# A change to a kernel

A Trainium2 kernel in raw Bass. Each change is traced through the code before it is run; then its result is given, and at the end why.

## The inputs

From the reference program:

~~~python
D_MODEL = 1024
BATCH = 1
SEQ = 256
DEPTH = 2
PLE_DIM = 256
N_NORMS = 6
EPS = 1e-6
D_RNN = 1024
N_RNN_BLOCKS = 16
RNN_BLOCK = D_RNN // N_RNN_BLOCKS
CONV_WIDTH = 4
LRU_C = 8.0
N_DIFF_HEADS = 8
DIFF_HEAD_DIM = 64
DIFF_V_DIM = 2 * DIFF_HEAD_DIM
D_QK = N_DIFF_HEADS * 2 * DIFF_HEAD_DIM
D_ATTN = N_DIFF_HEADS * DIFF_V_DIM
ROPE_THETA = 10000.0
Q_BLOCK = 128
D_FF = 3584
N_EXPERTS = 8
TOP_K = 2
N_DENSE_LAYERS = (DEPTH + 1) // 2
N_MOE_LAYERS = DEPTH // 2
D_IN = 2 * D_RNN + 2 * D_QK + D_ATTN + 2 * D_MODEL
SPLIT_POINTS = (D_RNN, 2 * D_RNN, 2 * D_RNN + D_QK, 2 * D_RNN + 2 * D_QK,
                2 * D_RNN + 2 * D_QK + D_ATTN, 2 * D_RNN + 2 * D_QK + D_ATTN + D_MODEL)
kernel_name = 'hybrid_rglru_diffattn_moe_block'
~~~

The reference program's inputs, by name, type and shape:

~~~text
x: float32 [1, 256, 1024]
p: float32 [2, 1, 256, 256]
positions: int32 [1, 256]
norm_g: float32 [2, 6, 1024]
w_in: float32 [2, 1024, 7168]
conv_w: float32 [2, 4, 1024]
conv_b: float32 [2, 1024]
lru_wa: float32 [2, 16, 64, 64]
lru_ba: float32 [2, 1024]
lru_wx: float32 [2, 16, 64, 64]
lru_bx: float32 [2, 1024]
lru_lam: float32 [2, 1024]
diff_lambda: float32 [2, 4, 64]
subln_g: float32 [2, 128]
w_proj_a: float32 [2, 1024, 1024]
w_proj_b: float32 [2, 1024, 1024]
w_out: float32 [2, 1024, 1024]
ffn_w_gate: float32 [1, 1024, 3584]
ffn_w_up: float32 [1, 1024, 3584]
ffn_w_down: float32 [1, 3584, 1024]
router_w: float32 [1, 1024, 8]
moe_w_gate: float32 [1, 8, 1024, 3584]
moe_w_up: float32 [1, 8, 1024, 3584]
moe_w_down: float32 [1, 8, 3584, 1024]
ple_w_proj: float32 [2, 256, 1024]
ple_w_gate: float32 [2, 1024, 1024]
~~~

## The kernel

This version passes the check below. Parts that the changes do not touch are left out, as marked.

~~~python
import math
from contextlib import ExitStack
import numpy as np
import concourse.bass as bass
from concourse import mybir
ALU = mybir.AluOpType
ACT = mybir.ActivationFunctionType
AX = mybir.AxisListType
F32 = mybir.dt.float32
F32R = mybir.dt.float32r
I32 = mybir.dt.int32
P = 128
D = 1024
SEQ = 256
DEPTH = 2
KT = D // P
# ... lines 17 to 25 left out
EXPERTS = 8
NEG = -1e30
TOKENS = P
MAX_EXTRA = 3
MAX_JOBS = EXPERTS + MAX_EXTRA
CH = 2048
RAW = 6
# ... lines 33 to 36 left out
FFN = 42
PP0 = MIX
FFN0 = PP0 + 1
GATE0 = FFN0 + FFN
BASE = (0, GATE0 + 4)
PLEP1 = BASE[1] + MIX
MOE0 = PLEP1 + 1
# ... lines 44 to 53 left out
SLOTS = MAX_JOBS * TOKENS
# ... lines 55 to 57 left out
def bass_hybrid_rglru_diffattn_moe(nc, x, p, positions, norm_g, w_in, conv_w, conv_b, lru_wa, lru_ba, lru_wx,
# ... lines 59 to 62 left out
    with ctx:
# ... lines 64 to 83 left out
        MASK = keep("MASK", [P, SEQ])
# ... lines 85 to 88 left out
        SPLAM = keep("SPLAM", [P, DEPTH * KT])
        GSUB = keep("GSUB", [P, DEPTH])
# ... lines 91 to 112 left out
        HHL = at("HHL", a0, [P, 2, KT, SEQ], F32R)
        HH, HL = HHL[:, 0], HHL[:, 1]
        o_rin = a0 + 16 * KB
        a1 = beside(o_rin, HELD)
        RIN = at("RIN", o_rin, [P, KT, SEQ + 3])
        o_bd = o_rin + 8 * KB + LANE
        BD = at("BD", o_bd, [P, 2, KT, P])
# ... lines 120 to 135 left out
        Q = at("Q", o_q, [P, KT, SEQ])
        K = at("K", o_q + 8 * KB, [P, KT, SEQ])
        SGB = at("SGB", o_q + 8 * KB, [P, BLK, D])
        V = at("V", o_q + 16 * KB, [P, BLK, D])
        o_sga = o_q + 24 * KB
        SGA = at("SGA", o_sga, [P, BLK, D])
# ... lines 142 to 161 left out
        ZG = (at("ZG0", o_q + 4 * KB, [P, D]), at("ZG1", a1 + 60 * KB, [P, D]), at("ZG2", o_q + 12 * KB, [P, D]),
              at("ZG3", o_q + 4 * KB, [P, D]), at("ZG4", a0 + 52 * KB, [P, D]), at("ZG5", o_q + 12 * KB, [P, D]))
        ZGB = {2: at("ZGB2", o_q + 16 * KB, [P, D]), 5: at("ZGB5", o_sga, [P, D])}
# ... lines 165 to 190 left out
        WNOW = at("WNOW", o_l + 160, [P, 1])
# ... lines 192 to 197 left out
        PLACE = at("PLACE", o_l + 512, [P, 5, BLK, EXPERTS])
# ... lines 199 to 213 left out
        BZ, DZ, RZ, BX, DX, RC = range(6)
        LAST = STAT[:, 20:21]
        HALVED = STAT[:, 21:23]
        h_rows = nc.dram_tensor("h_rows", (SEQ, D), F32, kind="Internal").ap()
        y_rows = nc.dram_tensor("y_rows", (SLOTS + 1, D), F32, kind="Internal").ap()
        lists = nc.dram_tensor("lists", (SLOTS + TOKENS, 2), F32, kind="Internal").ap()
        B = [ctx.enter_context(nc.psum_tensor(f"bank{i}", [P, 512], F32)) for i in range(8)]
        def sem(name):
            return ctx.enter_context(nc.semaphore(name))
        s_w = [sem(f"s_w{i}") for i in range(RAW)]
        s_hi = sem("s_hi")
        s_lo = sem("s_lo")
        s_pe = sem("s_pe")
# ... lines 227 to 235 left out
        s_bdz = sem("s_bdz")
# ... lines 237 to 240 left out
        s_dc = sem("s_dc")
# ... lines 242 to 290 left out
        s_z = sem("s_z")
# ... lines 292 to 294 left out
        s_zb = sem("s_zb")
# ... lines 296 to 303 left out
        s_hf = sem("s_hf")
        s_hh = sem("s_hh")
        s_hl = sem("s_hl")
# ... lines 307 to 334 left out
        m_yd = sem("m_yd")
        s_pc = sem("s_pc")
        m_lz = sem("m_lz")
# ... lines 338 to 372 left out
        def straight(bank):
            return bank[:, :].rearrange("p (n a) -> p a n", a=2)
        def by_halves(row):
            return row.rearrange("p (a n) -> p a n", a=2)
# ... lines 377 to 383 stand in the diff
            return 4 * n + 2 * b + h + 1
        def pcount(n, b, h):
# ... lines 386 to 393 stand in the diff
        ROOTS = (0, 4, 5)
        LG, RANK, O1, O2, W1, W2, RK, CNT, TMP = range(9)
# ... lines 396 to 404 left out
        PP_BANK = ((0, 4), (1, 5))
        PP_LAST = (5, 0)
# ... lines 407 to 410 left out
        def _(sp):
# ... lines 412 to 469 left out
            gate, up = rows(ffn_w_gate[0]), rows(ffn_w_up[0])
# ... lines 471 to 501 left out
        def _(pool):
# ... lines 503 to 552 left out
            def gates(layer):
                for kind, w in enumerate((lru_wa, lru_wx)):
                    pairs = w[layer].rearrange("(t h) c d -> h c t d", h=2)
                    for h in range(2):
                        pool.dma_start(BD[HD * h:HD * h + HD, kind, :, HD * h:HD * h + HD], pairs[h]).then_inc(s_bd, 16)
            angles()
            pool.wait_ge(s_bdz, 1)
            gates(0)
            def exchange(layer):
                for i in range(8):
# ... lines 563 to 567 left out
                        pool.wait_ge(s_qr, n - 3)
                    for q in range(4):
# ... lines 570 to 575 stand in the diff
            def power_x(m, b):
                pool.wait_ge(s_xb, 2 * m + b + 1)
                nc.gpsimd.tensor_tensor(stat(RC, b), stat(BX, b), MHALF[:, :], ALU.pow).then_inc(s_rc, 1)
            def gain_row(dst, layer, n, s):
                pool.dma_start(dst[:, :], norm_g[layer, n:n + 1].partition_broadcast(P)[:, 0, :]).then_inc(s, 16)
# ... lines 581 to 583 left out
            for b in range(BLK):
                power_z(0, b)
            for b in range(BLK):
                power_x(1, b)
            pool.wait_ge(f_l, FT // 2)
# ... lines 589 to 594 stand in the diff
                pool.wait_ge(s_zp, n)
                nc.gpsimd.tensor_tensor(dst, src, row, ALU.mult).then_inc(s_gz, 1)
            pool.wait_ge(s_g, 48)
            gained_rows(1, ZG[2][:, half(0)], Z[0][:, 0, half(0)], GROW[2][:, half(0)])
            power_z(2, 0)
            gained_rows(3, ZGB[2][:, half(0)], Z[0][:, 1, half(0)], GROW[2][:, half(0)])
# ... lines 601 to 620 stand in the diff
            gain_row(GROW[3], 1, 1, s_g)
            gain_row(HROW, 1, 2, s_gh)
# ... lines 623 to 654 left out
            def places():
# ... lines 656 to 670 left out
                late, rest_ = PLACE[:, 0, :, 0:2], PLACE[:, 0, :, 2:4]
# ... lines 672 to 715 left out
            with pool.Fori(0, jobs - 1) as j:
# ... lines 717 to 725 left out
                pool.dma_start(y_rows[bass.ds(TOKENS * j, TOKENS), :], Y[:, :]).then_inc(m_yd, 16)
            pool.wait_ge(m_gl, 2 * jobs)
            pool.sem_inc(m_row, 1)
            pool.wait_ge(m_yd, 16 * jobs + 16)
            pool.sem_inc(m_pass, 1)
            for b in range(BLK):
                for c, dst in enumerate((FACC, FTWO)):
                    pool.indirect_dma_start(dst[:, b, :], None, y_rows[:, :],
                                            bass.IndirectOffsetOnAxis(ap=RI[:, 1, b, c:c + 1], axis=0)).then_inc(m_f, 16)
            pool.wait_ge(m_f, 64)
            for b in range(BLK):
                for h in range(2):
                    f = FACC[:, b, half(h)]
# ... lines 739 to 745 stand in the diff
            def link(ins):
                chain[0] += 1
# ... lines 748 to 751 left out
            def load(dst, src, s):
                act.dma_start(dst, src).then_inc(s, 16)
# ... lines 754 to 756 left out
            def table(f):
                if tables[0]:
                    act.wait_ge(s_tb, tables[0])
                tables[0] += 1
                nc.scalar.activation(JUNK[:, :], EPSC[:, :], f).then_inc(s_tb, 1)
            def hi(b, jobs=0, parts=range(2)):
                act.wait_ge(s_w[b % RAW], 16 * (b // RAW + 1) + 16 * (FFN // RAW) * jobs)
                for e in parts:
                    if not (isinstance(jobs, int) and b + FFN * jobs < SPL):
# ... lines 766 to 774 stand in the diff
            def gcol(layer, n, t):
                i = (layer * N_NORMS + n) * KT + t
                return V1[:, i:i + 1]
# ... lines 778 to 783 left out
            def square_z(n, b, h):
                if n in (0, 3):
                    if b == 0:
                        act.wait_ge(s_z, (1 if n == 0 else 8) + h)
                    else:
                        act.wait_ge(s_pe, 2 * (BASE[n // 3] + 36 + 2 * h + 2))
                    square(B[Z_BANK[b][h]][:, :], ssz(b, h), s_zq)
                elif n == 1:
                    if (b, h) == (1, 1):
                        act.wait_ge(s_pe, 2 * (FFN0 + FFN))
                    else:
                        act.wait_ge(s_z, 3 + 2 * b + h)
                    square(B[Z_BANK[b][h]][:, :], ssz(b, h), s_zq)
                else:
                    act.wait_ge(s_zp, pcount(n, b, h))
                    src = FACC if n == 4 else Z[n // 3]
                    square(src[:, b, part(0) if n != 4 and (b, h) == (1, 1) else half(h)], ssz(b, h), s_zq)
            def root_z(n, b):
                act.wait_ge(s_zb, 2 * n + b + 1)
                halved = n in (2, 5) and b == 1
                if halved:
                    act.wait_ge(s_zd, n // 3 + 1)
                else:
                    act.wait_ge(s_zq, zcount(n, b, 1))
                nc.scalar.activation(stat(DZ, b), LAST[:, 0:1] if halved else ssz(b, 1), ACT.Sqrt, bias=stat(BZ, b),
                                     scale=1.0 / D).then_inc(s_zs, 1)
# ... lines 810 to 816 left out
            def root_x(m, b):
                act.wait_ge(s_xb, 2 * m + b + 1)
                act.wait_ge(s_xq, 4 * m + 2 * b + 2)
                nc.scalar.activation(stat(DX, b), ssx(b, 1), ACT.Sqrt, bias=stat(BX, b),
                                     scale=1.0 / D).then_inc(s_xs, 1)
            def gained(m, b, h, dst, s):
                layer, n = m // 3, 2 * (m % 3)
                act.wait_ge(s_tp, tcount(m, b, h))
# ... lines 825 to 832 stand in the diff
            table(ACT.Sqrt)
            square_x(0, 0)
            act.wait_ge(s_tq, 1)
            nc.scalar.activation(V1[:, :], B[3][:, 0:98], ACT.Copy).then_inc(s_tc, 1)
            act.wait_ge(s_tc, 1)
            high(0, 0, 0)
            high(0, 0, 1)
# ... lines 840 to 846 left out
            nc.scalar.activation(V2[:, :], B[3][:, 128:256], ACT.Copy).then_inc(s_tc, 1)
            for b in range(BLK):
                root_x(0, b)
            def sines():
                act.wait_ge(s_r0, 1)
                act.wait_ge(s_sgn, 4)
                nc.scalar.activation(SIN[:, :], TT[:, 0, :], ACT.Sin, scale=SGN[:, 0:1]).then_inc(s_r1, 1)
# ... lines 854 to 870 left out
            def gate_functions(layer, j):
                for t in (2 * j, 2 * j + 1):
                    act.wait_ge(s_gt, KT * layer + t + 1)
                    bank = B[3 if t % 2 == 0 else 7]
# ... lines 875 to 879 left out
                    nc.scalar.activation(TH[:, t, :], T2[:, t, :], ACT.Tanh,
                                         scale=SPLAM[:, col:col + 1]).then_inc(s_ga, 1)
# ... lines 882 to 886 left out
            def evict(layer, c, blk):
# ... lines 888 to 893 left out
                if c < 16:
                    act.wait_ge(s_rc, 6 * layer + 2)
                    nc.scalar.activation(by_halves(V[:, blk, half(h)]), src, ACT.Copy,
                                         scale=stat(RC, blk)).then_inc(s_eva, 1)
                else:
# ... lines 899 to 903 left out
                    dst = SGA if c < 24 else SGB
                    nc.scalar.activation(by_halves(dst[:, blk, half(h)]), src, ACT.Tanh,
                                         scale=HALVED[:, blk:blk + 1]).then_inc(s_tg, 1)
            def merged_high(layer, h, blk):
                act.wait_ge(s_mt, 4 * layer + 2 * h + blk + 1)
                nc.scalar.activation(YAH[:, 4 * h:4 * h + 4, P * blk:P * blk + P],
                                     B[M_BANK[h][blk]][:, :].rearrange("p (t s) -> p t s", t=4), ACT.Copy,
                                     scale=0.5).then_inc(s_mh, 1)
            def mixer(layer):
                b = BASE[layer]
                for c in range(MIX - 4):
# ... lines 915 to 977 left out
                    if c == 27:
                        act.wait_ge(s_oc, HEADS * (layer + 1))
                        nc.scalar.activation(HSD[:, :], HSQ[:, :], ACT.Sqrt, bias=EPSC[:, 0:1],
                                             scale=1.0 / P).then_inc(s_os, 1)
                    if c in (29, 30):
                        g = c - 29
                        act.wait_ge(s_ot, 2 * layer + g + 1)
                        for i in (2 * g, 2 * g + 1):
                            ins = nc.scalar.activation(YBH[:, 2 * i:2 * i + 2, :], bank2(4 + i), ACT.Copy,
                                                       scale=GSUB[:, layer:layer + 1])
# ... lines 988 to 1003 left out
            def gate_part(layer, jobs, q):
                if q == 0:
                    act.wait_ge(s_zh, layer + 1)
                else:
                    act.wait_ge(s_pe, 2 * ((MOE0 if layer else GATE0) + 4) + 2 * FFN * jobs)
                act.wait_ge(s_rc, 6 * layer + 6)
                nc.scalar.activation(Z[layer][:, 1, part(q)], B[PP_LAST[q]][:, 0:256], ACT.Sigmoid,
                                     scale=stat(RC, 1)).then_inc(s_pg, 1)
            def gate(layer, jobs, b, h):
                n = 3 * layer + 2
                if b == 0:
                    act.wait_ge(s_z, (10 if layer else 6) + h)
                else:
                    act.wait_ge(s_pe, 2 * ((MOE0 if layer else GATE0) + 2 * h + 2) + 2 * FFN * jobs)
                act.wait_ge(s_rc, 2 * n + b + 1)
                nc.scalar.activation(by_halves(Z[layer][:, b, half(h)]), straight(B[PP_BANK[b][h]]), ACT.Sigmoid,
                                     scale=stat(RC, b)).then_inc(s_pg, 1)
# ... lines 1021 to 1041 left out
            def dense(s, b, it):
                for n in range(2):
                    nb = b + n + SPL
                    act.wait_ge(s_w[nb % RAW], 16 * (nb // RAW + 1) + 32 * it)
                    for e in range(2):
                        act.wait_ge(s_pe, 2 * (b + n) + e + 1 + 24 * it)
                        r = slice(HC * e, HC * e + HC)
                        nc.scalar.activation(whi[nb % SPL][:, r], raw[nb % RAW][:, r], ACT.Copy).then_inc(s_hi, 1)
# ... lines 1050 to 1053 left out
                nc.scalar.activation(FH[:, bass.ds(2 * s, 2), :] if not isinstance(s, int) else pair(FH, s),
                                     FA[:, q, :].rearrange("p (t s) -> p t s", t=2), ACT.Copy).then_inc(f_h, 1)
# ... lines 1056 to 1065 left out
            square_z(1, 0, 0)
            square_z(1, 0, 1)
            root_z(1, 0)
            square_z(1, 1, 0)
            high(2, 0, 0)
            hi(GATE0 + 1)
            square_z(1, 1, 1)
# ... lines 1073 to 1082 stand in the diff
            gate(0, 0, 0, 1)
            square_z(2, 0, 0)
            square_z(2, 0, 1)
            gate(0, 0, 1, 0)
            hi(BASE[1], parts=(0,))
            high(3, 0, 0)
            gate_part(0, 0, 0)
# ... lines 1090 to 1139 left out
            def job(j, last):
                nc.scalar.activation(JUNK[:, :], EPSC[:, :], ACT.Silu)
                for c in range(FFN):
                    if c == FFN - 1:
# ... lines 1144 to 1146 left out
                        for h in range(2):
                            nc.scalar.activation(by_halves(Y[:, half(h)]), straight(B[4 + h]), ACT.Copy,
                                                 scale=WNOW[:, 0:1]).then_inc(m_y, 1)
# ... lines 1150 to 1156 left out
                    if c - 1 in TURN_M:
                        f = TURN_M.index(c - 1)
                        act.wait_ge(m_t, 7 * j + f + 1)
                        nc.scalar.activation(ATH[:, 4 * f:4 * f + 4, :], B[6][:, :].rearrange("p (t s) -> p t s", t=4),
                                             ACT.Copy).then_inc(m_th, 1)
                    if c in TURN_X:
                        u = TURN_X.index(c)
                        act.wait_ge(m_g, 2 * j + u + 1)
                        nc.scalar.activation(XGH[:, 4 * u:4 * u + 4, :],
                                             B[7][:, :].rearrange("p (t s) -> p t s", t=4), ACT.Copy).then_inc(m_gh, 1)
            with act.Fori(0, jobs - 1) as j:
                job(j, False)
            job(act.value_load(JINFO[0:1, 4:5], min_val=EXPERTS - 1, max_val=MAX_JOBS - 1), True)
            table(ACT.Sqrt)
            square_z(4, 0, 0)
            square_z(4, 0, 1)
            root_z(4, 0)
# ... lines 1174 to 1201 stand in the diff
            chain = [0]
            def mark(ins):
                chain[0] += 1
                ins.then_inc(s_dc, 1)
                return chain[0]
            def link(ins):
                dve.wait_ge(s_dc, mark(ins))
# ... lines 1209 to 1213 left out
            def lo(b, jobs=0):
                for e in range(2):
                    lo_half(b, e, jobs)
            def lo_half(b, e, jobs=0, late=False):
                dve.wait_ge(s_hi, 2 * b + e + 1 + 2 * FFN * jobs)
                r = slice(HC * e, HC * e + HC)
                i = SPL if late else b % SPL
                v.tensor_tensor(wlo[i][:, r], raw[b % RAW][:, r], whi[i][:, r].bitcast(F32),
                                ALU.subtract).then_inc(s_lo, 1)
            for s, n in ((f_g, 2), (f_a, 2), (m_a, 2), (m_tl, 1)):
                dve.sem_inc(s, n)
            def gcol(layer, n, t):
                i = (layer * N_NORMS + n) * KT + t
# ... lines 1227 to 1239 stand in the diff
            def mean_z(n, b):
                dve.wait_ge(s_zq, zcount(n, b, 0))
                link(v.tensor_scalar(stat(BZ, b), ssz(b, 0), 1.0 / D, EPS, ALU.mult, ALU.add))
                dve.wait_ge(s_zq, zcount(n, b, 1))
                return v.scalar_tensor_tensor(out=stat(BZ, b), in0=ssz(b, 1), scalar=1.0 / D, in1=stat(BZ, b),
                                              op0=ALU.mult, op1=ALU.add)
# ... lines 1246 to 1249 left out
            def mean_of_three(done):
                dve.wait_ge(s_dc, done)
# ... lines 1252 to 1256 left out
                v.scalar_tensor_tensor(out=stat(BZ, 1), in0=LAST[:, 0:1], scalar=1.0 / D, in1=stat(BZ, 1),
                                       op0=ALU.mult, op1=ALU.add).then_inc(s_zb, 1)
# ... lines 1259 to 1264 left out
            def bias_x(m, b):
                dve.wait_ge(s_xq, 4 * m + 2 * b + 1)
                v.tensor_scalar(stat(BX, b), ssx(b, 0), 1.0 / D, EPS, ALU.mult, ALU.add).then_inc(s_xb, 1)
# ... lines 1268 to 1273 left out
            last_g = [[0, 0], [0, 0]]
            def gain_z(n, b, h):
                if n in (0, 1, 3):
                    dve.wait_ge(s_zq, zcount(n, b, h))
                    src = straight(B[Z_BANK[b][h]])
                else:
                    dve.wait_ge(s_zp, pcount(n, b, h))
                    src = by_halves((FACC if n == 4 else Z[n // 3])[:, b, half(h)])
                dve.wait_ge(s_g, 16 * (n + 1))
                dst = ZGB[n] if b == 1 and n in ZGB else ZG[n]
                if b == 1 and n not in ZGB:
                    dve.wait_ge(s_xn, xcount(n, 0, h))
                last_g[b][h] = mark(v.tensor_tensor(by_halves(dst[:, half(h)]), src, by_halves(GROW[n][:, half(h)]),
# ... lines 1287 to 1293 stand in the diff
                dve.wait_ge(s_dc, last_g[b][h])
                v.scalar_tensor_tensor(out=X[:, b, half(h)], in0=src[:, half(h)], scalar=stat(RZ, b),
                                       in1=X[:, b, half(h)], op0=ALU.mult, op1=ALU.add).then_inc(s_xn, 1)
            def add_z(n, b):
                inverse_z(n, b)
                for h in range(2):
                    add_half(n, b, h)
# ... lines 1301 to 1305 left out
            def convolve(layer, j):
                link(scaled(RIN[:, 2 * j:2 * j + 2, 3:], (j + 2) % 3))
                dve.sem_inc(s_evd, 1)
                if j == 0:
                    dve.wait_ge(s_bdz if layer else s_pool, 3 if layer else 7)
# ... lines 1311 to 1347 left out
            def rotate(layer, i):
                n = 8 * layer + i
                dst = pair(Q, i) if i < 4 else pair(K, i - 4)
# ... lines 1351 to 1415 left out
            def gated(layer, c, blk):
# ... lines 1417 to 1422 left out
                gate = by_halves((SGA if c < 32 else SGB)[:, blk, half(c % 4 // 2)])
# ... lines 1424 to 1436 left out
            def mixer(layer):
                b = BASE[layer]
                for c in range(MIX - 4):
# ... lines 1440 to 1473 left out
                    if c == 26:
                        dve.wait_ge(s_wt, HEADS * (layer + 1))
                        dve.wait_ge(s_yh, layer + 1)
                        v.tensor_tensor(YAL[:, :, :], GEL[:, :, :], YAH[:, :, :].bitcast(F32),
                                        ALU.subtract).then_inc(s_ya, 1)
# ... lines 1479 to 1493 left out
                    if c == 35:
# ... lines 1495 to 1498 left out
                        lo(b + c + SPL)
                        merged_low(layer, 1, 1)
            def split_p(layer):
                dve.wait_ge(s_ph, layer + 1)
# ... lines 1503 to 1509 stand in the diff
                v.tensor_tensor(z, z, PP[layer][:, b, half(h)], ALU.mult).then_inc(s_zp, 1)
            def embedded_part(layer, q):
# ... lines 1512 to 1565 left out
            def dense(s, b, it):
# ... lines 1567 to 1597 left out
                v.tensor_tensor(FL[:, to, :], fa, FH[:, to, :].bitcast(F32), ALU.subtract).then_inc(f_l, 1)
# ... lines 1599 to 1608 left out
            add_z(1, 0)
            gain_z(1, 1, 0)
            bias_z(1, 1)
            rest(2, 0, 0)
            lo_half(GATE0 + 1, 0)
            gain_z(1, 1, 1)
            add_z(1, 1)
# ... lines 1616 to 1625 stand in the diff
            embedded(0, 0, 1)
            gain_z(2, 0, 1)
            mean_z(2, 0).then_inc(s_zb, 1)
            inverse_z(2, 0)
            dve.wait_ge(s_gz, 1)
            add_half(2, 0, 0)
            add_half(2, 0, 1)
# ... lines 1633 to 1724 left out
            def job(j, last):
                for c in range(FFN):
# ... lines 1727 to 1743 left out
                    if c - 1 in TURN_M:
                        f = TURN_M.index(c - 1)
                        dve.wait_ge(m_th, 7 * j + f + 1)
                        v.tensor_tensor(ATL[:, 4 * f:4 * f + 4, :], B[6][:, :].rearrange("p (t s) -> p t s", t=4),
                                        ATH[:, 4 * f:4 * f + 4, :].bitcast(F32), ALU.subtract).then_inc(m_tl, 1)
                    if c in TURN_X:
                        u = TURN_X.index(c)
                        dve.wait_ge(m_gh, 2 * j + 2 + u + 1)
                        v.tensor_tensor(XGL[:, 4 * u:4 * u + 4, :], B[7][:, :].rearrange("p (t s) -> p t s", t=4),
                                        XGH[:, 4 * u:4 * u + 4, :].bitcast(F32), ALU.subtract).then_inc(m_gl, 1)
# ... lines 1754 to 1766 left out
            gain_z(4, 0, 0)
            bias_z(4, 0)
# ... lines 1769 to 1808 stand in the diff
            mm = nc.tensor.matmul
            def turns(row):
                return row.rearrange("p (a n) -> p n a", a=2)
            def three_turned(dst, w, x, sl_w, sl_x, start, stop):
# ... lines 1813 to 1817 left out
            def three(dst, w, x, sl_w, sl_x, weights_stay, start, stop):
                wh, wl = w[0][sl_w], w[1][sl_w]
                xh, xl = x[0][sl_x], x[1][sl_x]
                if not weights_stay and dst.shape[-1] == 512:
                    return three_turned(dst, w, x, sl_w, sl_x, start, stop)
                if weights_stay:
                    xh, xl = turns(xh), turns(xl)
                terms = ((wh, xh), (wh, xl), (wl, xh)) if weights_stay else ((xh, wh), (xh, wl), (xl, wh))
                for n, (a, b) in enumerate(terms):
                    ins = mm(dst, a, b, start=start and n == 0, stop=stop and n == 2, skip_group_check=True)
                return ins
            A = slice(None)
            def wslot(b, late=False):
                i = SPL if late else b % SPL
                return whi[i], wlo[i]
            def split(b, e, jobs=0, turns=0):
                pe.wait_ge(s_lo, 2 * b + e + 1 + 2 * FFN * jobs + 24 * turns)
            def chunk8(b, x, bank, ready=None, jobs=0, turns=0):
                for k in range(KT):
# ... lines 1837 to 1844 left out
                    if k % 4 == 3:
                        ins.then_inc(s_pe, 1)
            def chunk8_joined(b, banks, it):
                for k in range(KT):
                    if k % 4 == 0:
                        split(b, k // 4, 0, it)
                    for t in range(2):
# ... lines 1852 to 1854 left out
                        ins = mm(B[banks[t]][:, 0:SEQ], wlo[b % SPL][:, cols], turns(HH[:, k, :]), start=False,
                                 stop=k == KT - 1, skip_group_check=True)
                    if k % 4 == 3:
                        ins.then_inc(s_pe, 1)
            def chunk8_first(b, m, bank, jobs=0):
                out = [B[bank][:, SEQ * t:SEQ * t + SEQ] for t in range(2)]
# ... lines 1861 to 1867 stand in the diff
                           skip_group_check=True)
# ... lines 1869 to 1875 stand in the diff
                                 skip_group_check=True)
                    if k % 4 == 3:
                        ins.then_inc(s_pe, 1)
            def tokens8(b, x, blk, k0, bank, release, ready=None, jobs=0, middle=None, late=False):
                for k in range(4):
                    if k % 2 == 0:
                        split(b, k // 2, jobs)
                    if ready:
                        ready(k0 + k)
                    ins = three(B[bank][:, :], wslot(b, late), x, (A, half(k)), (A, k0 + k, slice(P * blk, P * blk + P)),
                                False, k0 + k == 0, k0 + k == KT - 1)
                    if release and k % 2 == 1:
                        ins.then_inc(s_pe, 1)
                    if middle and k == 1:
                        middle()
# ... lines 1891 to 1898 stand in the diff
                       stop=False, skip_group_check=True)
                    mm(B[bank][:, :], HH[:, 4 * h + k, x], turns(wlo[b % SPL][:, half(k)]), start=False, stop=False,
# ... lines 1901 to 1908 stand in the diff
                        ins.then_inc(s_pe, 1)
                return ins
            def turn_x(m, b, h, free=None):
                if m:
                    pe.wait_ge(s_xn, xcount(m - 1, b, h))
# ... lines 1914 to 1922 stand in the diff
                                              IDENT[:, :])
                ins.then_inc(s_tp, 1)
            def idle_work(bank, n):
                for _ in range(n):
                    mm(B[bank][:, 0:SEQ], ONES[:, :], COS[:, :], start=True, stop=True)
            def inverse_row(m, bank):
# ... lines 1929 to 1942 left out
            turn_x(0, 0, 1)
            for h in range(2):
                turn_x(0, 1, h)
            warm(IDLE[1])
            def first_chunks():
# ... lines 1948 to 1963 stand in the diff
                                ins.then_inc(s_pe, 1)
# ... lines 1965 to 1978 left out
            def gate_products(layer, t):
# ... lines 1980 to 1986 left out
                bank = B[3 if t % 2 == 0 else 7]
# ... lines 1988 to 2041 left out
            def token_chunk(layer, c):
# ... lines 2043 to 2047 left out
                for blk in range(BLK):
# ... lines 2049 to 2051 left out
                    ins = tokens8(BASE[layer] + c, x, blk, 4 * (c % 2), unit_bank(u), blk == 1)
                    if c % 2 == 1 and blk == 0:
                        ins.then_inc(s_b0, 1)
            def values_first():
                b, m = BASE[1], 3
                for blk in range(BLK):
                    x = slice(P * blk, P * blk + P)
# ... lines 2059 to 2066 stand in the diff
                                mm(B[blk][:, :], HH[:, 4 * n + k, x], turns(w[(b + n) % SPL][:, half(k)]),
                                   start=n == 0 and k == 0 and w is whi, stop=False, skip_group_check=True)
# ... lines 2069 to 2076 stand in the diff
                                ins.then_inc(s_pe, 1)
                    if blk == 0:
# ... lines 2079 to 2086 left out
            def mixer(layer):
                b = BASE[layer]
                for c in range(MIX - 4):
                    bank = c % 3
# ... lines 2091 to 2122 left out
            def merge_out(layer):
# ... lines 2124 to 2128 left out
                tokens8(b + 1, y, 0, 4, Z_BANK[0][0], False).then_inc(s_z, 1)
                tokens8(b, y, 1, 0, Z_BANK[1][0], True)
                pe.wait_ge(s_ml, 4 * layer + 4)
                tokens8(b + 1, y, 1, 4, Z_BANK[1][0], True)
                tokens8(b + 2, y, 0, 0, Z_BANK[0][1], False)
                tokens8(b + 3, y, 0, 4, Z_BANK[0][1], False).then_inc(s_z, 1)
                tokens8(b + 2, y, 1, 0, Z_BANK[1][1], True)
                turn_x(m, 0, 0)
# ... lines 2137 to 2143 stand in the diff
                    ins.then_inc(r_lg, 1)
            def embed(layer):
                b = (PP0, PLEP1)[layer]
                pe.wait_ge(s_pl, layer + 1)
                for blk in range(BLK):
                    for h in range(2):
                        last = (blk, h) == (1, 1)
                        for k in range(PKT):
# ... lines 2152 to 2155 left out
                            if last:
                                ins.then_inc(s_pe, 1)
                        if not last:
                            ins.then_inc(s_pz, 1)
                        if (blk, h) == (0, 1):
                            turn_x(3 * layer + 1, 1, 0)
                            if layer:
                                turn_x(4, 1, 1)
                                logits(0)
                                logits(1)
                        if (blk, h, layer) == (1, 0, 0):
# ... lines 2167 to 2197 stand in the diff
                            ins.then_inc(s_pe, 1)
                    if q == 0:
# ... lines 2200 to 2286 left out
            with pe.Fori(0, jobs) as j:
                for c in range(FFN):
# ... lines 2289 to 2304 left out
                    elif c < GU:
                        f, part = c // 4, c % 4
                        bank = 2 * (f % 2) + part // 2
# ... lines 2308 to 2383 left out
~~~

## The check

Each version is built for the chip and then run in the instruction-level simulator with its race detector on. The run must end, and the outputs must be finite and agree with the reference within bounds. A version can fail by a data race, a semaphore race, a deadlock, NaN or inf, wrong values, a read of memory that it has not written, or a refusal by the build. The simulator fills memory that was never written with NaN and refuses most reads of bytes that still belong to an earlier tile. The race detector takes semaphore waits and drains, with what follows from them, as order. Queue order serves between TensorE's matmuls and transposes, except in the row-tile case below; on another engine it does not order a compute instruction's write after an earlier compute instruction's read, whatever the distance. It also counts as data races, when nothing orders them, two engines on one PSUM bank and 32-partition quadrant, reads included; two matmuls from different row tiles of one tiling mode into one bank and quadrant; and two Pool instructions in which different Q7 cores both read or both write the same 16 partitions, the cores being counted from each operand's start partition. A wait on an engine's compute instruction covers its earlier compute instructions. Most reads of SBUF or PSUM bytes last written under another tensor's name are refused, padding included.

## Change 1, to the kernel above

~~~diff
--- before.py
+++ after.py
@@ -377,7 +377,7 @@
         def half(h):
             return slice(512 * h, 512 * h + 512)
         def order(n, b, h):
-            return 2 * h + b + 1 if n in (0, 3) else 2 * b + h + 1
+            return 2 * b + h + 1 if n in (1, 2, 4) else 2 * h + b + 1
         def zcount(n, b, h):
             return 4 * n + order(n, b, h) - (1 if n > 2 or (n, b) == (2, 1) else 0)
         def xcount(n, b, h):
@@ -386,8 +386,8 @@
             return {2: 0, 4: 5, 5: 9}[n] + order(n, b, h)
         def part(q):
             return slice(512 + 256 * q, 768 + 256 * q)
-        def hcount(m, b, t):
-            return 16 * (m if m < 4 else m - 1) + 8 * b + t + 1
+        def hcount(m, b, h):
+            return 4 * (m if m < 4 else m - 1) + 2 * b + h + 1
         def tcount(m, b, h):
             return 4 * m + 2 * b + h + 1
         block = ctx.enter_context(nc.Block())
@@ -570,6 +570,15 @@
                         r, other = 32 * q, 32 * (q ^ 1)
                         pool.dma_start(QW[r:r + 32, i % 4, :, :], QT[other:other + 32, i % 3, :, :]).then_inc(s_qs[i % 4], 16)
             exchange(0)
+            zeros = MASK[:, 0:P]
+            pool.dma_start(lists.rearrange("(j s) w -> s j w", s=TOKENS),
+                           zeros[:, 0:2 * MAX_JOBS + 2].rearrange("p (j w) -> p j w", w=2)).then_inc(m_lz, 16)
+            pool.dma_start(y_rows[TOKENS * (EXPERTS - 1):SLOTS, :].rearrange("(s j) (e d) -> s (j e) d", s=TOKENS, d=P),
+                           zeros.unsqueeze(1).to_broadcast([P, (MAX_EXTRA + 1) * KT, P])).then_inc(m_yd, 16)
+            pool.dma_start(y_rows[SLOTS:SLOTS + 1, :].rearrange("a (e d) -> a e d", d=P),
+                           zeros[0:1, :].unsqueeze(1).to_broadcast([1, KT, P])).then_inc(m_yd, 16)
+            pool.wait_ge(m_lz, 16)
+            pool.wait_ge(m_yd, 32)
             def power_z(n, b):
                 pool.wait_ge(s_zb, 2 * n + b + 1)
                 nc.gpsimd.tensor_tensor(stat(RZ, b), stat(BZ, b), MHALF[:, :], ALU.pow).then_inc(s_zs, 1)
@@ -589,6 +598,8 @@
             gain_row(GROW[1], 0, 3, s_g)
             pool.wait_ge(s_pe, 2 * (FFN0 + FFN))
             gain_row(GROW[2], 0, 5, s_g)
+            pool.memset(BD[:, :, :, :], 0.0).then_inc(s_bdz, 1)
+            pool.memset(RIN[:, :, 0:3], 0.0).then_inc(s_bdz, 1)
             for b in range(BLK):
                 power_x(2, b)
             def gained_rows(n, dst, src, row):
@@ -601,20 +612,9 @@
             gained_rows(4, ZGB[2][:, part(0)], Z[0][:, 1, part(0)], GROW[2][:, part(0)])
             power_z(2, 1)
             gained_rows(5, ZGB[2][:, part(1)], Z[0][:, 1, part(1)], GROW[2][:, part(1)])
-            pool.wait_ge(s_pe, 2 * (GATE0 + 2))
-            pool.memset(BD[:, :, :, :], 0.0).then_inc(s_bdz, 1)
-            pool.memset(RIN[:, :, 0:3], 0.0).then_inc(s_bdz, 1)
-            pool.wait_ge(s_bdz, 3)
-            zeros = BD[:, 0, :, :].rearrange("p k n -> p (k n)")
-            pool.dma_start(lists.rearrange("(j s) w -> s j w", s=TOKENS),
-                           zeros[:, 0:2 * MAX_JOBS + 2].rearrange("p (j w) -> p j w", w=2)).then_inc(m_lz, 16)
-            pool.dma_start(y_rows[TOKENS * (EXPERTS - 1):SLOTS, :].rearrange("(j s) d -> s j d", s=TOKENS),
-                           zeros.unsqueeze(1).to_broadcast([P, MAX_EXTRA + 1, D])).then_inc(m_yd, 16)
-            pool.dma_start(y_rows[SLOTS:SLOTS + 1, :], zeros[0:1, :]).then_inc(m_yd, 16)
             for b in range(BLK):
                 power_x(3, b)
-            pool.wait_ge(m_lz, 16)
-            pool.wait_ge(m_yd, 32)
+            pool.wait_ge(s_bdz, 3)
             gates(1)
             exchange(1)
             pool.wait_ge(s_yb, 4)
@@ -739,7 +739,6 @@
                     nc.gpsimd.tensor_tensor(f, f, FTWO[:, b, half(h)], ALU.add).then_inc(m_fa, 1)
             pool.wait_ge(s_zp, 9)
             gain_row(GROW[5], 1, 5, s_g)
-            power_z(5, 0)
         @block.scalar
         def _(act):
             chain = [0]
@@ -766,9 +765,9 @@
                         act.wait_ge(s_pe, 2 * (b - SPL) + e + 1 + 2 * FFN * jobs)
                     r = slice(HC * e, HC * e + HC)
                     nc.scalar.activation(whi[b % SPL][:, r], raw[b % RAW][:, r], ACT.Copy).then_inc(s_hi, 1)
-            def hi_late(b, jobs=0):
-                act.wait_ge(s_w[b % RAW], 16 * (b // RAW + 1) + 16 * (FFN // RAW) * jobs)
-                act.wait_ge(s_pe, 2 * (b - 3) + 2 * FFN * jobs)
+            def hi_late(b):
+                act.wait_ge(s_w[b % RAW], 16 * (b // RAW + 1))
+                act.wait_ge(s_pe, 2 * (b - 3))
                 for e in range(2):
                     r = slice(HC * e, HC * e + HC)
                     nc.scalar.activation(whi[SPL][:, r], raw[b % RAW][:, r], ACT.Copy).then_inc(s_hi, 1)
@@ -825,8 +824,9 @@
                 bank = B[T_BANK[m][b][h]]
                 for i in range(4):
                     t = 4 * h + i
-                    nc.scalar.activation(dst[:, t, P * b:P * b + P], bank[:, P * i:P * i + P], ACT.Copy,
-                                         scale=gcol(layer, n, t)).then_inc(s, 1)
+                    ins = nc.scalar.activation(dst[:, t, P * b:P * b + P], bank[:, P * i:P * i + P], ACT.Copy,
+                                               scale=gcol(layer, n, t))
+                ins.then_inc(s, 1)
             def high(m, b, h):
                 gained(m, b, h, HH, s_hh)
             act.wait_ge(s_id, 3)
@@ -1073,10 +1073,10 @@
             root_z(1, 1)
             high(2, 0, 1)
             hi(GATE0 + 2)
-            table(ACT.Sigmoid)
+            hi_late(GATE0 + 3)
             high(2, 1, 0)
             high(2, 1, 1)
-            hi_late(GATE0 + 3)
+            table(ACT.Sigmoid)
             for b in range(BLK):
                 square_x(2, b)
             gate(0, 0, 0, 0)
@@ -1174,28 +1174,29 @@
             hi(MOE0 + 2, jobs, (0,))
             high(5, 0, 0)
             high(5, 0, 1)
-            hi(MOE0 + 2, jobs, (1,))
-            hi_late(MOE0 + 3, jobs)
             square_z(4, 1, 0)
             square_z(4, 1, 1)
             root_z(4, 1)
+            hi(MOE0 + 2, jobs, (1,))
+            high(5, 1, 0)
+            high(5, 1, 1)
             square_x(5, 0)
             root_x(5, 0)
-            high(5, 1, 0)
-            high(5, 1, 1)
             square_x(5, 1)
             root_x(5, 1)
+            hi(MOE0 + 3, jobs)
             table(ACT.Sigmoid)
             gate(1, jobs, 0, 0)
+            square_z(5, 0, 0)
+            gate(1, jobs, 1, 0)
+            square_z(5, 1, 0)
             gate(1, jobs, 0, 1)
-            square_z(5, 0, 0)
+            gate_part(1, jobs, 0)
             square_z(5, 0, 1)
-            gate(1, jobs, 1, 0)
-            gate_part(1, jobs, 0)
-            square_z(5, 1, 0)
             square_z(5, 1, 1)
             gate_part(1, jobs, 1)
             table(ACT.Sqrt)
+            root_z(5, 0)
             root_z(5, 1)
         @block.vector
         def _(dve):
@@ -1227,13 +1228,14 @@
                 return V1[:, i:i + 1]
             def rest(m, b, h):
                 layer, n = m // 3, 2 * (m % 3)
-                dve.wait_ge(s_hh, hcount(m, b, 4 * h + 3))
+                dve.wait_ge(s_hh, hcount(m, b, h))
                 bank = B[T_BANK[m][b][h]]
                 for i in range(4):
                     t = 4 * h + i
-                    v.scalar_tensor_tensor(out=HL[:, t, P * b:P * b + P], in0=bank[:, P * i:P * i + P],
-                                           scalar=gcol(layer, n, t), in1=HH[:, t, P * b:P * b + P].bitcast(F32),
-                                           op0=ALU.mult, op1=ALU.subtract).then_inc(s_hl, 1)
+                    ins = v.scalar_tensor_tensor(out=HL[:, t, P * b:P * b + P], in0=bank[:, P * i:P * i + P],
+                                                 scalar=gcol(layer, n, t), in1=HH[:, t, P * b:P * b + P].bitcast(F32),
+                                                 op0=ALU.mult, op1=ALU.subtract)
+                ins.then_inc(s_hl, 1)
             def bias_z(n, b):
                 dve.wait_ge(s_zq, zcount(n, b, 0))
                 v.tensor_scalar(stat(BZ, b), ssz(b, 0), 1.0 / D, EPS, ALU.mult, ALU.add).then_inc(s_zb, 1)
@@ -1287,7 +1289,7 @@
                                                     ALU.mult))
             def inverse_z(n, b):
                 dve.wait_ge(s_zs, 2 * n + b + 1)
-                if n not in (0, 2) and (n, b) != (5, 0):
+                if n not in (0, 2):
                     link(v.reciprocal(stat(RZ, b), stat(DZ, b)))
             def add_half(n, b, h):
                 src = ZGB[n] if b == 1 and n in ZGB else ZG[n]
@@ -1503,7 +1505,7 @@
                 v.tensor_tensor(PLO[:, :, :], PF[:, layer, :, :], PHI[:, :, :].bitcast(F32),
                                 ALU.subtract).then_inc(s_pl, 1)
             def embedded(layer, b, h):
-                i = 5 * layer + order(2, b, h)
+                i = 5 * layer + order(3 * layer + 2, b, h)
                 dve.wait_ge(s_pp, 4 * layer + 4)
                 dve.wait_ge(s_pg, i)
                 z = Z[layer][:, b, half(h)]
@@ -1616,10 +1618,10 @@
             lo_half(GATE0 + 1, 1)
             rest(2, 0, 1)
             lo(GATE0 + 2)
+            for e in range(2):
+                lo_half(GATE0 + 3, e, late=True)
             rest(2, 1, 0)
             rest(2, 1, 1)
-            for e in range(2):
-                lo_half(GATE0 + 3, e, late=True)
             for b in range(BLK):
                 mean_x(2, b)
             embedded(0, 0, 0)
@@ -1769,40 +1771,38 @@
             gain_z(4, 0, 1)
             add_z(4, 0)
             lo_half(MOE0 + 1, 1, jobs)
-            rest(5, 0, 0)
             combined(2)
             combined(3)
+            rest(5, 0, 0)
             gain_z(4, 1, 0)
+            gain_z(4, 1, 1)
             bias_z(4, 1)
-            gain_z(4, 1, 1)
-            dve.wait_ge(s_dc, last_g[1][1])
-            rest(5, 0, 1)
-            lo_half(MOE0 + 2, 0, jobs)
             inverse_z(4, 1)
             add_half(4, 1, 0)
+            rest(5, 0, 1)
+            add_half(4, 1, 1)
+            lo_half(MOE0 + 2, 0, jobs)
+            rest(5, 1, 0)
             lo_half(MOE0 + 2, 1, jobs)
-            add_half(4, 1, 1)
-            lo_half(MOE0 + 3, 0, jobs, True)
-            lo_half(MOE0 + 3, 1, jobs, True)
+            rest(5, 1, 1)
             bias_x(5, 0)
             inverse_x(5, 0)
-            rest(5, 1, 0)
-            rest(5, 1, 1)
             bias_x(5, 1)
             inverse_x(5, 1)
+            lo(MOE0 + 3, jobs)
             embedded(1, 0, 0)
             gain_z(5, 0, 0)
+            bias_z(5, 0)
+            embedded(1, 1, 0)
+            gain_z(5, 1, 0)
             embedded(1, 0, 1)
             gain_z(5, 0, 1)
-            mean_z(5, 0).then_inc(s_zb, 1)
-            add_z(5, 0)
-            embedded(1, 1, 0)
-            gain_z(5, 1, 0)
             embedded_part(1, 0)
             gain_part(0)
             mean_z(5, 1).then_inc(s_zb, 1)
             embedded_part(1, 1)
             gain_part(1)
+            add_z(5, 0)
             add_z(5, 1)
         @block.tensor
         def _(pe):
@@ -1861,7 +1861,8 @@
                 for k in range(KT):
                     if k % 4 == 0:
                         split(b, k // 4, jobs)
-                    pe.wait_ge(s_hh, hcount(m, 1, k))
+                    if k % 4 == 0:
+                        pe.wait_ge(s_hh, hcount(m, 1, k // 4))
                     for t in range(2):
                         cols = slice(256 * k + P * t, 256 * k + P * t + P)
                         mm(out[t], whi[b % SPL][:, cols], turns(HH[:, k, :]), start=k == 0 and t == 0, stop=False,
@@ -1869,7 +1870,8 @@
                         mm(out[t], wlo[b % SPL][:, cols], turns(HH[:, k, :]), start=False, stop=False,
                            skip_group_check=True)
                 for k in range(KT):
-                    pe.wait_ge(s_hl, hcount(m, 1, k))
+                    if k % 4 == 0:
+                        pe.wait_ge(s_hl, hcount(m, 1, k // 4))
                     for t in range(2):
                         cols = slice(256 * k + P * t, 256 * k + P * t + P)
                         ins = mm(out[t], whi[b % SPL][:, cols], turns(HL[:, k, :]), start=False, stop=k == KT - 1,
@@ -1891,8 +1893,8 @@
                 return ins
             def tokens8_first(b, m, blk, h, bank, release, jobs, middle=None):
                 x = slice(P * blk, P * blk + P)
+                pe.wait_ge(s_hh, hcount(m, blk, h))
                 for k in range(4):
-                    pe.wait_ge(s_hh, hcount(m, blk, 4 * h + k))
                     if k % 2 == 0:
                         split(b, k // 2, jobs)
                     mm(B[bank][:, :], HH[:, 4 * h + k, x], turns(whi[b % SPL][:, half(k)]), start=k + h == 0,
@@ -1901,8 +1903,8 @@
                        skip_group_check=True)
                     if middle and k == 1:
                         middle()
+                pe.wait_ge(s_hl, hcount(m, blk, h))
                 for k in range(4):
-                    pe.wait_ge(s_hl, hcount(m, blk, 4 * h + k))
                     ins = mm(B[bank][:, :], HL[:, 4 * h + k, x], turns(whi[b % SPL][:, half(k)]), start=False,
                              stop=h == 1 and k == 3, skip_group_check=True)
                     if release and k % 2 == 1:
@@ -1914,9 +1916,9 @@
                 else:
                     pe.wait_ge(s_ldx[b], 16)
                 if m in (1, 2) and b == 1:
-                    pe.wait_ge(s_hl, hcount(m, 0, 4 * h + 3))
+                    pe.wait_ge(s_hl, hcount(m, 0, h))
                 if m == 4 and b == 1:
-                    pe.wait_ge(s_hf, 4 * h + 4)
+                    pe.wait_ge(s_hf, h + 1)
                 for i in range(4):
                     t = 4 * h + i
                     ins = nc.tensor.transpose(B[T_BANK[m][b][h]][:, P * i:P * i + P], X[:, b, P * t:P * t + P],
@@ -1948,16 +1950,16 @@
                 for n in range(2):
                     r = [slice(P * blk, P * blk + P) for blk in range(BLK)]
                     for blk in range(BLK):
+                        pe.wait_ge(s_hh, hcount(0, blk, n))
                         for k in range(4):
-                            pe.wait_ge(s_hh, hcount(0, blk, 4 * n + k))
                             if k % 2 == 0:
                                 split(n, k // 2)
                             for w in (whi, wlo):
                                 mm(B[blk][:, :], HH[:, 4 * n + k, r[blk]], turns(w[n][:, half(k)]),
                                    start=n == 0 and k == 0 and w is whi, stop=False, skip_group_check=True)
                     for blk in range(BLK):
+                        pe.wait_ge(s_hl, hcount(0, blk, n))
                         for k in range(4):
-                            pe.wait_ge(s_hl, hcount(0, blk, 4 * n + k))
                             ins = mm(B[blk][:, :], HL[:, 4 * n + k, r[blk]], turns(whi[n][:, half(k)]), start=False,
                                      stop=n == 1 and k == 3, skip_group_check=True)
                             if blk == 1 and k % 2 == 1:
@@ -2059,8 +2061,8 @@
                     if blk == 0:
                         pe.wait_ge(s_pg, 5)
                     for n in range(2):
+                        pe.wait_ge(s_hh, hcount(m, blk, n))
                         for k in range(4):
-                            pe.wait_ge(s_hh, hcount(m, blk, 4 * n + k))
                             if k % 2 == 0:
                                 split(b + n, k // 2)
                             for w in (whi, wlo):
@@ -2069,8 +2071,8 @@
                             if (blk, n, k) == (0, 1, 1):
                                 turn_x(m, 1, 0)
                                 turn_x(m, 1, 1)
+                        pe.wait_ge(s_hl, hcount(m, blk, n))
                         for k in range(4):
-                            pe.wait_ge(s_hl, hcount(m, blk, 4 * n + k))
                             ins = mm(B[blk][:, :], HL[:, 4 * n + k, x], turns(whi[(b + n) % SPL][:, half(k)]), start=False,
                                      stop=n == 1 and k == 3, skip_group_check=True)
                             if blk == 1 and k % 2 == 1:
@@ -2137,7 +2139,8 @@
                 tokens8(b + 3, y, 1, 4, Z_BANK[1][1], True, middle=lambda: turn_x(m, 0, 1))
             def logits(b):
                 for k in range(KT):
-                    pe.wait_ge(s_hf, 8 * b + k + 1)
+                    if k % 4 == 0:
+                        pe.wait_ge(s_hf, 2 * b + k // 4 + 1)
                     ins = mm(B[6][:, EXPERTS * b:EXPERTS * b + EXPERTS], HF[:, k, P * b:P * b + P], RW[:, k, :],
                              start=k == 0 and b == 0, stop=k == KT - 1, skip_group_check=True)
                 if b:
@@ -2167,31 +2170,28 @@
                             turn_x(1, 1, 1)
             def embed_gates(b, jobs, layer):
                 m = 3 * layer + 2
+                tokens8_first(b, m, 0, 0, PP_BANK[0][0], False, jobs)
                 x = (HH, HL)
-                tokens8_first(b, m, 0, 0, PP_BANK[0][0], False, jobs)
+                tokens8_first(b + 1, m, 0, 1, PP_BANK[0][0], False, jobs, lambda: turn_x(m, 1, 0)).then_inc(s_z, 1)
+                turn_x(m, 1, 1)
                 if layer == 0:
-                    tokens8_first(b + 1, m, 0, 1, PP_BANK[0][0], False, jobs, lambda: turn_x(m, 1, 0)).then_inc(s_z, 1)
-                    turn_x(m, 1, 1)
-                    tokens8(b + 2, x, 0, 0, PP_BANK[0][1], False, None, jobs)
-                    tokens8(b + 3, x, 0, 4, PP_BANK[0][1], False, None, jobs, None, True).then_inc(s_z, 1)
-                else:
-                    tokens8_first(b + 1, m, 0, 1, PP_BANK[0][0], False, jobs).then_inc(s_z, 1)
-                    tokens8(b + 2, x, 0, 0, PP_BANK[0][1], False, None, jobs)
-                    tokens8(b + 3, x, 0, 4, PP_BANK[0][1], False, None, jobs, lambda: turn_x(m, 1, 0),
-                            True).then_inc(s_z, 1)
-                    turn_x(m, 1, 1)
+                    tokens8(b + 2, x, 0, 0, PP_BANK[0][1], False)
+                    tokens8(b + 3, x, 0, 4, PP_BANK[0][1], False, late=True).then_inc(s_z, 1)
                 tokens8_first(b, m, 1, 0, PP_BANK[1][0], True, jobs)
                 tokens8_first(b + 1, m, 1, 1, PP_BANK[1][0], True, jobs)
                 if layer == 0:
                     turn_x(3, 0, 0)
                     turn_x(3, 0, 1)
+                else:
+                    tokens8(b + 2, x, 0, 0, PP_BANK[0][1], False, None, jobs)
+                    tokens8(b + 3, x, 0, 4, PP_BANK[0][1], False, None, jobs).then_inc(s_z, 1)
                 for q in range(2):
                     if q:
                         pe.wait_ge(s_pg, 5 * layer + 1)
                     for k in range(KT):
                         if k % 2 == 0:
                             split(b + 2 + k // 4, k % 4 // 2, jobs)
-                        ins = three(B[PP_LAST[q]][:, 0:256], wslot(b + 2 + k // 4, k >= 4), (HH, HL),
+                        ins = three(B[PP_LAST[q]][:, 0:256], wslot(b + 2 + k // 4, layer == 0 and k >= 4), (HH, HL),
                                     (A, slice(512 * (k % 4) + 256 * q, 512 * (k % 4) + 256 * q + 256)),
                                     (A, k, slice(P, 2 * P)), False, k == 0, k == KT - 1)
                         if q and k % 2 == 1:
~~~

### Trace

1. Hunks in order.
 - `order`: n=5 changes to h-major. `hcount` goes to 4 per m.
 - Pool: zero fills of `lists`/`y_rows` move before `power_z(0)` and read `MASK[:, 0:P]`. Memsets of `BD`/`RIN` move up to the FFN end. `s_pe`, `m_lz` and `m_yd` waits move or go. `power_z(5,0)` goes.
 - ACT: `hi_late` loses `jobs`; `gained` increments once per four; `hi_late(GATE0+3)` and `table(Sigmoid)` swap round the highs; the layer-1 tail is reordered and gains `root_z(5,0)`.
 - DVE: `rest` increments once per four; `inverse_z(5,0)` takes a reciprocal; `embedded` uses the new order; the late lo moves; the tail is reordered.
 - PE: waits on `s_hh`, `s_hl`, `s_hf` go per half; `embed_gates` is reordered for layer 1, and the late slot serves layer 0 only.

2. Do the per-half counts match? `gained` now does `ins.then_inc(s, 1)` after the fourth ACTIVATE, four per m. `hcount(0,0,0)`=1; `hcount(2,1,0)`=8+2+1=11, and `high(2,0,0)`, `(2,0,1)`, `(2,1,0)` follow eight earlier increments; `hcount(5,1,1)`=4*4+4=20, since m=4 goes to `s_hf`. One wait covers the three earlier instructions, as ACT and DVE queues are strict FIFO in the Trainium skill's PSUM page and a wait covers earlier instructions of that engine. `chunk8_first` waits at k=0 and k=4 for `hcount(m,1,0)` and `hcount(m,1,1)`, which also imply b=0. `logits`: b=1, k=4 gives 2+1+1=4, and `turn_x(4,1,1)` waits 2. All printed users are converted; waits in left-out lines cannot be checked.

3. Are the zero shapes right? `lists` has 1408+128=1536 rows, j=12; the source has 24 columns, 12 by 2. `y_rows[896:1408]` is 512 rows; s=128, j=4, e=8, d=128, so `(j e)`=32, with steps 1024 and 128 that merge (8*128=1024). The broadcast is `[P, 4*8, P]`, equal. The last row is `[1,8,128]` on both sides. The DMA total stays 16 on `m_lz` and 32 on `m_yd`, both waited in full at once.

4. Is `MASK[:, 0:P]` zero and written by then? Its writer is left out. `MASK` is allocated by `keep` with SEQ columns; with `NEG = -1e30` an additive causal mask for 128 query rows has its first 128 columns at zero. Before the fill, Pool has passed `pool.wait_ge(s_bdz, 1)` and the waits in `exchange(0)`; a Pool write ahead of the awaited memset would be covered. The printed lines neither prove nor deny the contents.

5. Do the moved memsets hit live bytes? `BD` sits at `o_rin + 8*KB + LANE`, `RIN` at `o_rin = a0+16 KB`, directly above `HHL`, which is 2*8*256*4=16 KB, so the gate's HH/HL operands are clear. Pool has passed `s_pe >= 2*(FFN0+FFN)`, so layer-0 `gate_products` reads and FFN reads are complete. The old `s_pe 2*(GATE0+2)` wait stood after `gained_rows(5, ...)`, whose `s_zp >= 5` already implied all four gate chunks, so the old place did shelter readers through that point. ZG1, ZG2 and ZGB2 lie at `a1+60 KB` or in `o_q`. The addresses of `Z`, `PP` and `GROW` are left out; no printed one overlaps. `gates(1)` still follows `wait_ge(s_bdz, 3)`, and DVE's `convolve` waits 3.

6. Late slot, layer 0. `hi_late(GATE0+3)` waits `s_pe` 2*GATE0, all FFN chunks, already met because `square_z(1,1,1)` waited that value. `s_hi` order GATE0+2, GATE0+3 is kept; DVE's lo follows the same order. No block-1 release is needed, so moving it ahead of `high(2,1,0)` cannot cycle.

7. Layer 1, `hi(MOE0+3)`. The slot distance in `hi_late`, b-3, suggests SPL=3; then `hi` waits for MOE0's halves, released in `tokens8_first(b, m, 1, 0, ..., True)`. PE now runs both block-1 chunks before b+3 is used. They need `high(5,1,*)` and `rest(5,1,*)`; ACT issues the highs before `hi(MOE0+3)`, DVE the rests before `lo(MOE0+3)`. `wslot` selects the ordinary slot when layer is 1. Even with a distance of two the release would come from MOE0+1, also earlier on PE. No cycle.

8. Does the m=5 chain cycle? DVE: `combined(2)`, `combined(3)`, `rest(5,0,0)`, gains, `bias_z(4,1)`, `inverse_z(4,1)`, `add_half(4,1,0)`, `rest(5,0,1)`, `add_half(4,1,1)`. ACT: highs 5,0, then `square_z(4,1,0)` with `pcount`=5+3=8, `root_z(4,1)`. PE reaches `turn_x(5,1,0)` in the middle of b+1, needing `s_xn` from `add_half(4,1,0)`, which needs only ACT work ahead of `high(5,1,0)`. It proceeds. The removed `s_dc` wait on `last_g[1][1]` is subsumed by the `link` in `inverse_z`.

9. Could the earlier `turn_x(5,1,0)` overwrite a bank still being read? `T_BANK` is left out. PE has by then waited `s_hl` for (5,0,0) and `s_hh` for (5,0,1), and `turn_x(5,1,1)` follows `s_hl` for (5,0,1). Same-h reuse is thus ordered, as m=2 asks explicitly. The gate banks are 0, 4, 1, 5; bank 4 is now filled later than before, removing pressure.

10. n=5 counts. `zcount(5,...)`=20+order-1: 20, 21, 22, 23 for (0,0), (1,0), (0,1), (1,1), ACT's square order. `pcount`: 10, 11, 12, 13, DVE's embedded order. `s_pg`: 6, 7, 8 for embedded, matching gates 00, 10, 01; parts give 9 and 10. PE's q=1 wait of 6 frees bank 0. `bias_z(5,0)` makes `s_zb` 11, `mean_z(5,1)` 12; `root_z(5,0)` waits 11 and 22 and raises `s_zs` to 11, and `inverse_z(5,0)` waits 11 before its reciprocal. Value: sqrt(ssz(0,1)/D + ssz(0,0)/D + EPS), then inverted, correct.

11. Same-engine hazards in that tail. RZ block 0 is rewritten after `add_half(4,0,h)` read it; `gain_z(4,1,h)` waited `xcount(4,0,h)`, so that is ordered. For RZ block 1, `add_half(4,1,1)` is covered through `s_xn`, `turn_x(5,1,1)`, `high`, `rest`. `s_zd` still gates `root_z(5,1)`; ACT issues `gate_part(1, jobs, 1)` before both roots, so DVE's last part can finish.

12. Forecast: every printed count and order closes. The riskiest accesses are the `MASK` read as zeros, supported by the `s_bdz` wait and mask form, and the earlier `BD`/`RIN` memset, closed against printed tensors by `s_pe 2*(FFN0+FFN)`. Their remaining risk is in left-out addresses. The version is expected to pass.

Verdict before the run: it passes the check (chance of passing: 77 in 100).

### Result

The version passed the check. It also gave the right result on a Trainium2 chip.

## Why change 1 passed

A near version deadlocked:

~~~text
DeadlockException: Deadlock detected!
simulate(): machine quiescent with 6 timeline(s) still parked — deadlock:
  Core 0: DVE waits for ACT, ACT waits for DVE.
  The program has branches, so an instruction said to be still to come may never run.
  Core 0: DVE is stuck at I-7156 (TensorTensor, kernel.py:1512): s_pg (Sem204) is 7 and must be >= 8. ACT I-4364 (Activation, kernel.py:1019) would add 1, but comes 3 instructions after I-4360, where ACT is stuck; 2 more instructions would add to it.
[cut]
~~~

From that version to this one:

~~~diff
--- before.py
+++ after.py
@@ -1506,5 +1506,5 @@
                                 ALU.subtract).then_inc(s_pl, 1)
             def embedded(layer, b, h):
-                i = 5 * layer + order(2, b, h)
+                i = 5 * layer + order(3 * layer + 2, b, h)
                 dve.wait_ge(s_pp, 4 * layer + 4)
                 dve.wait_ge(s_pg, i)
~~~

The riskiest place is the layer-1 tail, where ACT and DVE alternate over the four Z chunks. ACT now issues `gate(1, jobs, 1, 0)` second, then `square_z(5, 1, 0)`, then `gate(1, jobs, 0, 1)`. That square waits `s_zp` at `pcount(5, 1, 0)` = 9+2 = 11, which `embedded(1, 1, 0)` supplies. So `embedded(1, 1, 0)` may ask only for the second gate. With `order(3 * layer + 2, b, h)` it does: `order(5,1,0)` = 2*0+1+1 = 2, so it waits `s_pg` >= 5+2 = 7.

The near version kept `order(2, b, h)`, which is 2*1+0+1 = 3, so the wait was for 8. Its message shows DVE with `s_pg` at 7 needing 8. I-4364, which would add 1, comes after ACT's stuck I-4360. That is likely `square_z(5, 1, 0)` ahead of the third gate; the message does not name the call. The "2 more instructions" fit the two `gate_part` calls. Before the change, gates and counts were both b-major, so they agreed.

The deciding rule comes from the code and the message: a count must name the increment's place in the issuing engine's order, or a later increment that is issued before any wait of that engine that depends on the consumer, since an engine parked on a wait cannot reach its later increments.

The trace in hindsight. Step 10 decided it: "`s_pg`: 6, 7, 8 for embedded, matching gates 00, 10, 01" recounts correctly from `order(5, b, h)`, as do `pcount` 10 to 13 and `zcount` 20 to 23. It did not spell out the ACT and DVE cycle that a wait of 8 would make. Step 4 rested on a left-out writer of `MASK`; the pass settles its contents and order for the simulated run. Step 5 left addresses of `Z`, `PP` and `GROW` open, step 7 inferred `SPL`, and step 9 lacked `T_BANK`; the pass settles these for the checker. The correct chip result shows no harm there, but does not prove every order.

To carry over. When a change reorders the increments of a counting semaphore on one engine, recompute each consumer's expected count for each layer, and check that the increment it names is issued before any wait of that engine that depends on the consumer.
